# A change to a kernel

A Trainium2 kernel in raw Bass. Each change is traced through the code before it is run; then its result is given, and at the end why.

## The inputs

From the reference program:

~~~python
D_MODEL = 1024
BATCH = 1
SEQ = 512
DEPTH = 2
DEC_BATCH = 8
DEC_SEQ = 1
PAST_LEN = 1024
PAGE_SIZE = 128
N_MIXERS = 2
N_GLA_LAYERS = (DEPTH + 1) // 2
N_NSA_LAYERS = DEPTH // 2
D_FF = 4 * D_MODEL
EPS = 1e-6
GLA_HEADS = 4
GLA_DK_TOT = D_MODEL // 2
GLA_DV_TOT = D_MODEL
GLA_DK = GLA_DK_TOT // GLA_HEADS
GLA_DV = GLA_DV_TOT // GLA_HEADS
GLA_GATE_RANK = 16
GLA_TAU = 16.0
GLA_CHUNK = 64
GLA_IN = 2 * GLA_DK_TOT + 2 * GLA_DV_TOT + GLA_GATE_RANK
NSA_HEADS = 16
NSA_KV_HEADS = 4
NSA_GROUP = NSA_HEADS // NSA_KV_HEADS
HEAD_DIM = D_MODEL // NSA_HEADS
NSA_QD = NSA_HEADS * HEAD_DIM
NSA_KVD = NSA_KV_HEADS * HEAD_DIM
NSA_IN = NSA_QD + 6 * NSA_KVD + 3 * NSA_HEADS
L_CMP = 32
CMP_STRIDE = 16
CMP_HIDDEN = 4 * HEAD_DIM
L_SLC = 64
SLC_RATIO = L_SLC // CMP_STRIDE
N_SEL = 16
WINDOW = 512
NSA_QBLOCK = 64
ROT_DIM = HEAD_DIM // 4
ROPE_THETA = 500000.0
kernel_name = 'gla_nsa_hybrid_step'
~~~

The reference program's inputs, by name, type and shape:

~~~text
x_prompt: float32 [1, 512, 1024]
x_sample: float32 [8, 1, 1024]
state_gla: float32 [1, 8, 4, 128, 256]
cache_k_cmp: float32 [1, 80, 128, 4, 64]
cache_v_cmp: float32 [1, 80, 128, 4, 64]
cache_k_slc: float32 [1, 80, 128, 4, 64]
cache_v_slc: float32 [1, 80, 128, 4, 64]
cache_k_win: float32 [1, 8, 512, 4, 64]
cache_v_win: float32 [1, 8, 512, 4, 64]
page_table: int32 [8, 8]
norm_mix: float32 [2, 1024]
norm_mlp: float32 [2, 1024]
mlp_up: float32 [2, 1024, 4096]
mlp_down: float32 [2, 4096, 1024]
gla_w_in: float32 [1, 1024, 3088]
gla_w_gate2: float32 [1, 16, 512]
gla_b_gate: float32 [1, 512]
gla_g_out: float32 [1, 256]
gla_w_out: float32 [1, 1024, 1024]
nsa_w_in: float32 [1, 1024, 2608]
nsa_b_gate: float32 [1, 48]
nsa_g_q: float32 [1, 64]
nsa_g_k: float32 [1, 3, 64]
nsa_g_kcmp: float32 [1, 64]
nsa_cmp_pe: float32 [1, 2, 32, 64]
nsa_cmp_w1: float32 [1, 2, 32, 64, 256]
nsa_cmp_b1: float32 [1, 2, 256]
nsa_cmp_w2: float32 [1, 2, 256, 64]
nsa_w_out: float32 [1, 1024, 1024]
~~~

## The kernel

This version passes the check below. Parts that the changes do not touch are left out, as marked.

~~~python
import numpy as np
import concourse.bass as bass
from concourse import mybir
from contextlib import ExitStack
F32 = mybir.dt.float32
F32R = mybir.dt.float32r
BF16 = mybir.dt.bfloat16
I32 = mybir.dt.int32
ALU = mybir.AluOpType
ACT = mybir.ActivationFunctionType
AX = mybir.AxisListType
D = 1024
NP = 512
NS = 8
T = NP + NS
HT = T // 2
DC = D // 128
FF = 4 * D
FC = FF // 128
TT = NP // 128
EPS = 1e-6
NEG = -1e30
GH, DK, DV = 4, 128, 256
# ... lines 24 to 28 left out
KV, GQ = 4, 4
# ... lines 30 to 32 left out
CS = 16
# ... lines 34 to 38 left out
HH = PAST // CS
# ... lines 40 to 42 left out
PST = 5
LAG = 3
ROPED = {0, 1, 4, 5, 8, 9}
KOFF = [TT * SUB * (s * (s + 1) // 2) for s in range(NSUB + 1)]
# ... lines 47 to 50 left out
def _constant_columns():
    at = 0
# ... lines 53 to 60 left out
def _parameter_columns():
    at = 0
# ... lines 63 to 68 left out
def trunk(nc, ins, outs):
    ctx = ExitStack()
    with ctx:
# ... lines 72 to 80 left out
        at = {}
# ... lines 82 to 85 left out
        def carve(name, n):
            at[name] = (used[0], n)
            used[0] += n
            assert used[0] <= TOTAL, (name, used[0])
            return columns_of(used[0] - n, n)
        def cols(name, start, n):
            return columns_of(at[name][0] + start, n)
# ... lines 93 to 97 left out
        rstd = carve("rstd", T)
        rstd2 = carve("rstd2", T)
        eps_col = carve("eps_col", 1)
        identb = carve("identb", 64).bitcast(BF16)
        zerosb = carve("zerosb", 256).bitcast(BF16)
        used[0] = phase
        def C(name):
            a, n = CONSTS[name]
            return const[:, a:a + n]
        def P(name):
            a, n = PARAMS[name]
            return param[:, a:a + n]
        def part(name, start, *shape):
            return nc.alloc_sbuf_tensor_at(name, [128, *shape], F32R, offset=mem_base + 4 * start)
# ... lines 112 to 125 left out
        gq = carve("gq", GH * T).rearrange("p (h t) -> p h t", t=T)
        gk = carve("gk", GH * T).rearrange("p (h t) -> p h t", t=T)
        cum = carve("cum", GH * T).rearrange("p (h t) -> p h t", t=T)
        gr = carve("gr", DC * T).rearrange("p (c t) -> p c t", t=T)
        gv = carve("gv", 5 * D).rearrange("p (t n) -> p t n", n=D)
        assert used[0] == phase + 15520
        go = carve("go", DC * T).rearrange("p (c t) -> p c t", t=T)
        qe2 = carve("qe", 2 * NP).rearrange("p (s t) -> p s t", s=2)
        qp2 = carve("qp", 2 * NP).rearrange("p (s t) -> p s t", s=2)
        kd2 = carve("kd", 2 * NP).rearrange("p (s t) -> p s t", s=2)
        kp2 = carve("kp", 2 * KOFF[-1]).rearrange("p (s t) -> p s t", s=2)
# ... lines 137 to 153 stand in the diff
        sT = cols("hT", 0, 2 * D).rearrange("p (s c v) -> p s c v", s=2, c=TT)
        kdt2 = cols("hT", 2 * D, 2 * NP).rearrange("p (s c k) -> p s c k", s=2, c=TT)
        at2 = cols("hT", 3 * D, 2 * NP).rearrange("p (s c i) -> p s c i", s=2, c=TT)
        xin = cols("gr", 0, 4096).rearrange("p (t n) -> p t n", n=D)
        xins = cols("gv", 0, D)[0:NS, :]
        yout = cols("gq", 0, 4 * D).rearrange("p (t n) -> p t n", n=D)
        youts = cols("gv", 0, D)[0:NS, :]
# ... lines 161 to 186 left out
        nr2 = W(8 * T, 2 * T).rearrange("p (s t) -> p s t", s=2)
# ... lines 188 to 191 left out
        st2 = W(10 * T, 1024).rearrange("p (s n) -> p s n", s=2)
# ... lines 193 to 238 left out
        slot = [ctx.enter_context(nc.psum_tensor(f"slot{s}", [128, 2, 512], F32)) for s in range(4)]
        OUT_BANK, CMP_BANK = 4, 5
        slot += [slot[3][:, 0:1, :], slot[3][:, 1:2, :]]
        def sem(name):
            return ctx.enter_context(nc.semaphore(name))
# ... lines 244 to 250 left out
        gla_small_in = sem("gla_small_in")
        root_ready = sem("root_ready")
        bf_ready = sem("bf_ready")
# ... lines 254 to 262 left out
        heads_high_ready, ow_high_ready = sem("heads_high_ready"), sem("ow_high_ready")
# ... lines 264 to 272 left out
        gz_ready = sem("gz_ready")
        gv_ready = sem("gv_ready")
# ... lines 275 to 286 left out
        go_ready = sem("go_ready")
        s0_in = [sem(f"s0_in{g}") for g in range(2)]
        s0_scaled = sem("s0_scaled")
        s0_new = sem("s0_new")
        s0_out = [sem(f"s0_out{g}") for g in range(2)]
        od_full = sem("od_full")
        ogd_ready = sem("ogd_ready")
        qe_ready = sem("qe_ready")
        osq_ready = sem("osq_ready")
        on_ready = sem("on_ready")
# ... lines 297 to 363 left out
        def product(name, s):
            assert name not in turn
            turn[name] = (s, count[s])
            count[s] += 1
# ... lines 368 to 380 left out
        for c in range(GH):
            product(("gk", c), c % 2)
        for n in range(20):
            product(("gv", n), n % 2)
        for n in range(DC):
            product(("gr", n), n % 2)
# ... lines 387 to 398 stand in the diff
            product(("ms", 2 * layer + 1), 2)
            looped(("ff", layer), BLOCKS, [0, 1, 2, 3], PANELS)
# ... lines 401 to 417 left out
        for what, n in steps():
# ... lines 419 to 437 left out
        for what, r, sp in compression_steps():
# ... lines 439 to 474 left out
        for what, n in attention_steps():
# ... lines 476 to 505 left out
        def claim(eng, name, i=None, n=0):
            s, k = where(name, i, n)
            if not isinstance(k, int) or k > 0:
                eng.wait_ge(free[s], k)
            return slot[s], full[s]
        def await_product(eng, name, i=None, n=0):
            s, k = where(name, i, n)
            eng.wait_ge(full[s], k + 1)
            return slot[s], free[s]
# ... lines 515 to 539 left out
        def _(sp):
            assert CONSTS["ident"] == (0, 128)
            sp.dma_start(const[:, 0:128], ins["const"][:, 0:128]).then_inc(ident_in, 16)
            sp.dma_start(xins, ins["x_sample"].rearrange("b o n -> b (o n)")).then_inc(ident_in, 16)
# ... lines 544 to 547 left out
            sp.dma_start(param, ins["param"]).then_inc(consts_in, 16)
            sp.dma_start(const[:, 128:N_CONST], ins["const"][:, 128:N_CONST]).then_inc(consts_in, 16)
            def load_tile(t, s, k=None):
                k = t // 2 if k is None else k
                if not isinstance(k, int) or k > 0:
                    sp.wait_ge(tile_used[s], k)
                sp.dma_start(ring[:, s, :, :].rearrange("p c n -> p (c n)"),
                             ins["wt"][bass.ds(t, 1), :, :].rearrange("o p n -> p (o n)")
# ... lines 556 to 562 stand in the diff
                load_tile(t, t % 2)
            for g in range(2):
                sp.wait_ge(tile_used[g], TILE_GLA_OUT // 2)
# ... lines 566 to 571 stand in the diff
            def load_tiles(first, n):
                with sp.Fori(0, n // 2) as i:
                    for j in range(2):
# ... lines 575 to 577 left out
            for t in range(TILE_NSA_IN, TILE_NSA_OUT):
                load_tile(t, t % 2)
                if t == TILE_NSA_IN + 1:
                    sp.wait_ge(x_ready, X_FF0)
                    sp.dma_start(wgate.rearrange("p c n -> p (c n)"), ins["wgate"]).then_inc(nsa_small_in, 16)
                    sp.dma_start(w2.rearrange("p k c n -> p (k c n)"), ins["w2"]).then_inc(nsa_small_in, 16)
                    sp.dma_start(pages, ins["pages"]).then_inc(pages_in, 16)
                for i in {TILE_NSA_OUT - 2: range(3), TILE_NSA_OUT - 1: range(3, KINDS)}.get(t, ()):
                    sp.wait_ge(kvt_ready, 2 * i + 2)
                    for o, src in ((4 + 2 * i, kvt[:, 0:TT, 256 * i:256 * i + 256]),
                                   (5 + 2 * i, kvt[0:NS, TT, 256 * i:256 * i + 256])):
                        if o % 2 == 0:
                            dst = outs[o].rearrange("l o (t p) k d -> p (l o t) (k d)", p=128)
                        else:
                            dst = outs[o].rearrange("l b o k d -> (l b) (o k d)")
                        sp.dma_start(dst, src).then_inc(cmp_out if o in (4, 6) else kv_out, 16)
# ... lines 594 to 607 left out
            def win_load(cache, g, rows, s):
                sp.dma_start(rows, ins[cache][2 * g:2 * g + 2, :].rearrange("b (n f) -> (b n) f", n=HH)).then_inc(s, 16)
# ... lines 610 to 625 left out
        def _(pool):
            chain = [0]
            def link(ins_):
                chain[0] += 1
                ins_.then_inc(pool_chain, 1)
# ... lines 631 to 636 stand in the diff
                for s in range(NSUB):
                    w = SUB * (s + 1)
                    part = kp2[:, h % 2, KOFF[s]:KOFF[s + 1]].rearrange("p (c j) -> p c j", c=TT)
                    keys = gk[:, h, 0:NP].rearrange("p (c j) -> p c j", c=TT)[:, :, 0:w]
                    last = nc.gpsimd.tensor_tensor(part, part, keys, ALU.mult)
                last.then_inc(kp_ready, 1)
            def gla_weights_rest(n):
# ... lines 644 to 646 left out
                nc.gpsimd.tensor_tensor(gw_rest2[:, t % 2, :, columns], ring[:, t % 2, :, columns], high.bitcast(F32),
                                        ALU.subtract).then_inc(gw_rest_ready, 1)
            pool.wait_ge(wgr_high_ready, 1)
            nc.gpsimd.tensor_tensor(wgr_part[1][:, :, :], wgr, wgr_part[0][:, :, :].bitcast(F32), ALU.subtract)\
                .then_inc(wgr_rest_ready, 1)
            gla_weights_rest(0)
            for c in range(DC // 2):
                pool.wait_ge(mixed_high_ready, c + 1)
                nc.gpsimd.tensor_tensor(gh_part[1][:, c, :], hT[:, c, :], gh_part[0][:, c, :].bitcast(F32),
# ... lines 656 to 661 stand in the diff
                s, columns = (TILE_GLA_OUT + n // 4) % 2, slice(128 * (n % 4), 128 * (n % 4) + 128)
                pool.wait_ge(ow_high_ready, n + 1)
                nc.gpsimd.tensor_tensor(gw_rest2[:, s, :, columns], ring[:, s, :, columns],
                                        go_high_w[n % 4][:, :, :].bitcast(F32), ALU.subtract).then_inc(ow_rest_ready, 1)
            def out_rest(h):
                pool.wait_ge(heads_high_ready, h + 1)
# ... lines 668 to 670 left out
            for what, n in GLA_STEPS:
# ... lines 672 to 677 left out
                elif what == "nr" and n < 3:
                    pool.wait_ge(on_ready, n + 1)
                    o2, r2 = go[:, 2 * n:2 * n + 2, 0:NP], gr[:, 2 * n:2 * n + 2, 0:NP]
                    nc.gpsimd.tensor_tensor(o2, o2, r2, ALU.mult).then_inc(og_ready, 1)
                    if n == 2:
# ... lines 683 to 692 stand in the diff
                out_weights_rest(n)
            def gather(dst, cache, g, s):
                pool.indirect_dma_start(out=dst, out_offset=None, in_=ins[cache],
# ... lines 696 to 703 left out
            def projection_rest(n):
                pool.wait_ge(pw_high_ready, n + 1)
                if n == len(chunks):
                    nc.gpsimd.tensor_tensor(pw_part[0][1][:, :, 0:48], wgate, pw_part[0][0][:, :, 0:48].bitcast(F32),
                                            ALU.subtract).then_inc(pw_rest_ready, 1)
                    return
                t = TILE_NSA_IN + n // 4
                nc.gpsimd.tensor_tensor(pw_part[n % 2][1][:, :, :], ring[:, t % 2, :, 128 * (n % 4):128 * (n % 4) + 128],
                                        pw_part[n % 2][0][:, :, :].bitcast(F32), ALU.subtract).then_inc(pw_rest_ready, 1)
# ... lines 713 to 735 left out
            for r in range(10):
                nr = 128 if r % 5 < 4 else NP // CS
                pool.wait_ge(rows_in[r % 2], 16 * (r // 2 + 1))
                rows = rows16[r % 2][0:nr, :].rearrange("p (s k d) -> p k s d", s=CS, k=KV)
# ... lines 740 to 758 left out
            def scale_rows(n):
                w = 128 * (unit(n)[1] + 1)
                pool.wait_ge(weight_ready, n + 1)
                for a in range(2):
                    rows = pst[:, n % PST, a, 0:w]
# ... lines 764 to 777 left out
            for m in range(8):
# ... lines 779 to 799 left out
                rows = slc_keys if m < 4 else slc_values
# ... lines 801 to 807 left out
            pool.dma_start(outs[0].rearrange("o (t p) n -> p (o t) n", p=128), yout).then_inc(y_out, 16)
            pool.dma_start(outs[1].rearrange("b o n -> b (o n)"), youts).then_inc(y_out, 16)
            pool.wait_ge(y_out, 32)
            for g in range(2):
                pool.wait_ge(s0_out[g], 16)
# ... lines 813 to 816 left out
        def _(act):
            chain = [0]
            def link(ins_):
                chain[0] += 1
                ins_.then_inc(act_chain, 1)
                act.wait_ge(act_chain, chain[0])
            roots = [0]
            def root(out, name):
                ps, fr = await_product(act, name)
                nc.scalar.activation(halves(out), tok(ps), ACT.Sqrt, bias=eps_col).then_inc(root_ready, 1)
                roots[0] += 1
                act.wait_ge(root_ready, roots[0])
                act.sem_inc(fr, 1)
            def square(x_before, n, c):
                act.wait_ge(x_ready, x_before + c + 1)
# ... lines 832 to 838 stand in the diff
            nc.scalar.activation(wgr_part[0][:, :, :], wgr, ACT.Copy).then_inc(wgr_high_ready, 1)
            def gla_weights_high(n):
                t, columns, high = gla_weights(n)
                if n % 4 == 0:
                    act.wait_ge(tile_in[t % 2], 16 * (t // 2 + 1))
                nc.scalar.activation(high if t < 4 else high[:, :, :], ring[:, t % 2, :, columns], ACT.Copy)\
# ... lines 845 to 849 left out
            for c in range(DC):
                act.wait_ge(h_ready, c + 1)
                nc.scalar.activation(gh_part[0][:, c, :], hT[:, c, :], ACT.Copy).then_inc(mixed_high_ready, 1)
            ps, fr = await_product(act, "grank")
            nc.scalar.activation(halves(grank), ps[0:RANK, :, 0:HT], ACT.Copy).then_inc(grank_ready, 1)
            act.wait_ge(grank_ready, 1)
            act.sem_inc(fr, 1)
            for n in range(GH):
                ps, fr = await_product(act, ("gq", n))
                nc.scalar.activation(halves(gq[:, n, :]), tok(ps), ACT.Copy, scale=DK ** -0.5).then_inc(gz_ready, 1)
                act.wait_ge(gz_ready, n + 1)
# ... lines 861 to 863 left out
            for h in range(GH):
                ps, fr = await_product(act, ("gate", h))
                nc.scalar.activation(halves(cum[:, h, :]), tok(ps), ACT.Identity,
                                     bias=P("gla_b")[:, h:h + 1]).then_inc(gate_lin, 1)
                act.wait_ge(gate_lin, h + 1)
                act.sem_inc(fr, 1)
            for n in range(GH):
                ps, fr = await_product(act, ("gk", n))
                nc.scalar.activation(halves(gk[:, n, :]), tok(ps), ACT.Copy).then_inc(gz_ready, 1)
                act.wait_ge(gz_ready, GH + n + 1)
                act.sem_inc(fr, 1)
                gla_weights_high(8 + n)
            def exps_key(h):
# ... lines 877 to 879 left out
                nc.scalar.activation(kp2[:, h % 2, :], kp2[:, h % 2, :], ACT.Exp, scale=1 / TAU).then_inc(dif_exp, 1)
            def exps_query(h):
# ... lines 882 to 886 left out
                nc.scalar.activation(qe2[:, h % 2, :], cum[:, h, 0:NP], ACT.Exp, scale=1 / TAU)
                last_of = cum[:, h, 0:NP].rearrange("p (c j) -> p c j", c=TT)[:, :, 127]
                nc.scalar.activation(elast[:, h % 2, :], last_of, ACT.Exp, scale=1 / TAU).then_inc(qe_exp, 1)
            for n in range(20):
                if n == 0:
                    act.wait_ge(x_in[1], 16)
# ... lines 893 to 899 stand in the diff
                for block in {4: (12, 13), 9: (14, 15), 14: (16, 17)}.get(n, ()):
                    gla_weights_high(block)
                if n == 0:
                    link(nc.scalar.activation(logs, cum, ACT.Abs))
                elif n == 1:
                    link(nc.scalar.activation(logs, logs, ACT.Exp, scale=-1.0))
                elif n == 2:
                    nc.scalar.activation(logs, logs, ACT.Ln, bias=1.0).then_inc(gate_log, 1)
                elif n in (7, 11):
# ... lines 909 to 914 stand in the diff
                act.sem_inc(fr, 1)
                if n + 2 < DC:
                    gla_weights_high(18 + n)
            def out_weights_high(n):
                nc.scalar.activation(go_high_w[n % 4][:, :, :], ring[:, (TILE_GLA_OUT + n // 4) % 2, :,
                                                                    128 * (n % 4):128 * (n % 4) + 128],
                                     ACT.Copy).then_inc(ow_high_ready, 1)
# ... lines 922 to 927 stand in the diff
                    if h >= 2:
                        act.wait_ge(full[0], where(("u", h - 2))[1] + 1)
                    nc.scalar.activation(kdt2[:, h % 2, :, :], ps[:, 0, :].rearrange("p (c k) -> p c k", c=TT),
                                         ACT.Copy).then_inc(kt_ready, 1)
# ... lines 932 to 935 left out
                elif what == "xq":
                    exps_query(h)
# ... lines 938 to 945 stand in the diff
                    ps, fr = await_product(act, ("om", h))
                    if h >= 2:
                        act.wait_ge(on_ready, h - 1)
                    nc.scalar.activation((rstd2 if h % 2 else rstd)[:, 0:NP], ps[:, 0, :], ACT.Sqrt,
                                         bias=eps_col).then_inc(root_ready, 1)
                    roots[0] += 1
                    act.wait_ge(root_ready, roots[0])
# ... lines 953 to 959 left out
                elif what == "vb":
                    if h % 4 == 0:
                        act.wait_ge(s0_in[h // 4], 16)
                    for k in range(GH):
                        nc.scalar.activation(s0[:, h, k, :], s0[:, h, k, :], ACT.Copy,
                                             scale=edec[:, k, h:h + 1]).then_inc(s0_scaled, 1)
# ... lines 966 to 985 stand in the diff
            def projection_high(n):
                if n == len(chunks):
                    act.wait_ge(nsa_small_in, 32)
                    nc.scalar.activation(pw_part[0][0][:, :, 0:48], wgate, ACT.Copy).then_inc(pw_high_ready, 1)
# ... lines 990 to 993 left out
                nc.scalar.activation(pw_part[n % 2][0][:, :, :], ring[:, t % 2, :, 128 * (n % 4):128 * (n % 4) + 128],
                                     ACT.Copy).then_inc(pw_high_ready, 1)
            def nsa_out_weights_high(n):
                nc.scalar.activation(no_high_w[n % 4][:, :, :], ring[:, (TILE_NSA_OUT + n // 4) % 2, :,
                                                                    128 * (n % 4):128 * (n % 4) + 128],
                                     ACT.Copy).then_inc(ow_high_ready, 1)
            def feed_forward(layer, x_before):
                base = TILE_FF1 if layer else TILE_FF0
                def weights_high(i, k):
# ... lines 1003 to 1005 left out
                    nc.scalar.activation(w_part[k % 4][0][:, :, :], ring[:, s, :, 128 * (k % 4):128 * (k % 4) + 128],
                                         ACT.Copy).then_inc(w_high_ready, 1)
# ... lines 1008 to 1087 left out
            for what, r, sp in compression_steps():
# ... lines 1089 to 1104 left out
                elif what == "g":
# ... lines 1106 to 1109 left out
                    for c in range(2):
                        h2 = hid[:, c, :, :].rearrange("p m n -> p (m n)")[:, 0:rows_turned]
                        src = ps[:, c, 0:rows_turned] if g < 4 else ps[:, 1, 128 * c:128 * c + 128]
                        ins_ = nc.scalar.activation(h2, src, ACT.Gelu_apprx_tanh,
                                                    bias=hid_bias[:, 2 * kv + c:2 * kv + c + 1])
# ... lines 1115 to 1244 left out
        def _(dve):
            chain = [0]
            def link(ins_):
                chain[0] += 1
                ins_.then_inc(dve_chain, 1)
                dve.wait_ge(dve_chain, chain[0])
            roots = [0]
            def reciprocal_root(out):
                roots[0] += 1
                dve.wait_ge(root_ready, roots[0])
                link(nc.vector.reciprocal(out, out))
# ... lines 1256 to 1278 left out
            nc.vector.tensor_copy(identb, C("ident")).then_inc(bf_ready, 1)
# ... lines 1280 to 1300 left out
            def decay_exponents(h):
# ... lines 1302 to 1313 left out
                for s in range(NSUB):
                    w = SUB * (s + 1)
                    ref = SUB * s + SUB // 2 - 1
                    part = kp2[:, h % 2, KOFF[s]:KOFF[s + 1]].rearrange("p (c j) -> p c j", c=TT)
# ... lines 1318 to 1329 left out
            def causal(h):
                ps, fr = await_product(dve, ("at", h))
# ... lines 1332 to 1350 left out
                dve.wait_ge(st_ready, h + 1)
                dve.sem_inc(fr, 1)
            for h in range(2):
# ... lines 1354 to 1359 stand in the diff
                elif what == "db":
                    decay_keys(n)
                elif what == "dq":
                    decay_queries(n)
                elif what == "at":
# ... lines 1365 to 1367 left out
                elif what == "vb":
                    ps, fr = await_product(dve, ("vb", n))
                    vb = ps.rearrange("p a (h v) -> p (a h) v", h=2)
                    for h in range(GH):
                        dve.wait_ge(s0_scaled, GH * n + h + 1)
                        nc.vector.scalar_tensor_tensor(s0[:, n, h, :], vb[:, h, :], gk[:, h, NP + n:NP + n + 1],
                                                       s0[:, n, h, :], ALU.mult, ALU.add).then_inc(s0_new, 1)
                    dve.wait_ge(s0_new, GH * (n + 1))
                    dve.sem_inc(fr, 1)
                elif what == "nr":
                    scale = (rstd2 if n % 2 else rstd)[:, 0:NP]
                    reciprocal_root(scale)
                    for v in range(2):
# ... lines 1381 to 1397 stand in the diff
            dve.wait_ge(heads_high_ready, 5)
            nc.vector.tensor_tensor(go_part[1][:, 2 * GH - 2:2 * GH, 0:NP], o_last,
                                    go_part[0][:, 2 * GH - 2:2 * GH, 0:NP].bitcast(F32), ALU.subtract)\
                .then_inc(go_rest_ready["last_head"], 1)
            def add_to_x(name, before, layer):
                for c in range(DC):
# ... lines 1404 to 1408 left out
                    nc.vector.tensor_scalar(gx2[:, c % 2, :], xT[:, c, :],
                                            P("norm")[:, DC * (2 * layer + 1) + c:DC * (2 * layer + 1) + c + 1],
                                            None, ALU.mult).then_inc(gx_ready, 1)
                    add_squares(2 * layer + 1, c)
                    dve.wait_ge(h_high_ready, DC * layer + c + 1)
                    nc.vector.tensor_tensor(h_part[1][:, c, :], gx2[:, c % 2, :], h_part[0][:, c, :].bitcast(F32),
                                            ALU.subtract).then_inc(h_rest_ready, 1)
# ... lines 1416 to 1472 left out
            def add_rotated(n):
                kind, j = chunks[n]
                dve.wait_ge(cos_ready, turned[n] + 1)
                if kind == "q":
                    dst = nq[:, j, :]
                elif j < 4:
                    dst = z4[:, n % 4, :]
                else:
                    dst = nk[:, {4: 0, 5: 1, 8: 2, 9: 3}[j], :]
# ... lines 1482 to 1514 left out
                    link(nc.vector.tensor_copy(x[:, s, 512:514], cols("zerosb", 0, 2)))
# ... lines 1516 to 1660 left out
            link(nc.vector.tensor_tensor(fold, C("ident")[:, 0:32], C("ident")[:, 32:64], ALU.add))
            link(nc.vector.tensor_tensor(fold, fold, C("ident")[:, 64:96], ALU.add))
            link(nc.vector.tensor_tensor(fold, fold, C("ident")[:, 96:128], ALU.add))
# ... lines 1664 to 1756 left out
        def _(pe):
            mm = nc.tensor.matmul
            ident = C("ident")
# ... lines 1760 to 1810 left out
            for n in range(20):
# ... lines 1812 to 1814 left out
                rows = 128 if t < TT else NS
                ps, fu = claim(pe, ("gv", n))
                for k in range(DC):
                    high, rest = gw_high2[:, q % 2, k, :], gw_rest2[:, q // 2, k, 256 * (q % 2):256 * (q % 2) + 256]
                    for hp, w in ((0, high), (0, rest), (1, high)):
                        last = mm(ps[0:rows, 0, 0:256], gh_part[hp][:, k, 128 * t:128 * t + rows], w,
                                  start=k == 0 and w is high and hp == 0, stop=k == DC - 1 and hp == 1)
                last.then_inc(fu, 1)
                if n % 10 == 9:
# ... lines 1824 to 1838 stand in the diff
                if what == "kt":
                    pe.wait_ge(gdec_ready, h + 1)
                    ps, fu = claim(pe, ("kt", h))
                    for c in range(TT):
                        last = nc.tensor.transpose(ps[:, 0, 128 * c:128 * c + 128], kd2[:, h % 2, 128 * c:128 * c + 128], ident)
                    last.then_inc(fu, 1)
                elif what == "at":
# ... lines 1846 to 1851 stand in the diff
                            i0 = 128 * c + SUB * s
                            last = mm(ps[0:w, 0, i0:i0 + SUB], kp2[:, h % 2, KOFF[s] + w * c:KOFF[s] + w * c + w],
                                      qp2[:, h % 2, i0:i0 + SUB], start=False, stop=c == TT - 1 and s == NSUB - 1,
                                      skip_group_check=True)
# ... lines 1856 to 1863 left out
                elif what == "o":
# ... lines 1865 to 1868 left out
                    for v in range(2):
                        for c in range(TT):
# ... lines 1871 to 1873 left out
                            if c:
                                last = mm(o, sT[:, h % 2, c - 1, 128 * v:128 * v + 128],
                                          qe2[:, h % 2, 128 * c:128 * c + 128], start=False, stop=True)
                    last.then_inc(fu, 1)
                elif what == "vb":
                    if h:
# ... lines 1880 to 1900 stand in the diff
                    if n == 0 and k == 0:
                        pe.wait_ge(go_rest_ready["heads"], 3)
                        pe.wait_ge(go_rest_ready["decode"], 1)
# ... lines 1904 to 1907 left out
                split_products(ps, (go_high_w[n % 4], gw_rest2[:, t % 2, :, columns]), go_part, wait).then_inc(fu, 1)
# ... lines 1909 to 1929 left out
            for what, n in steps():
# ... lines 1931 to 1948 left out
                elif what == "gates":
                    pe.wait_ge(z_ready, len(chunks) + 1)
                    ps, fu = claim(pe, ("gates", 0))
                    for t in range(5):
                        rows = 128 if t < TT else NS
# ... lines 1954 to 2038 left out
            for what, n in attention_steps():
                if what == "cs":
# ... lines 2041 to 2043 left out
                    mm(sc, identb, hidden_b[:, t:t + 1, :].to_broadcast([128, 2 * GQ, CW]), start=True, stop=False,
                       skip_group_check=True)
# ... lines 2046 to 2138 left out
            for n, (g, half) in enumerate(jobs):
# ... lines 2140 to 2148 left out
                for o in range(2):
                    for p in range(2):
                        r = 64 * o + 32 * p
                        keys = kt4[n % 2][p].rearrange("q (s b n) -> q s b n", s=8, b=2)
                        last = mm(out[r:r + 32, :], lq4[:, p, 2 * g + o, :], keys[:, :, o, :], start=g == 0, stop=g == 3,
                                  skip_group_check=True)
# ... lines 2155 to 2158 left out
            parts = [sslw[:, HH * s:HH * s + 128] for s in range(CS + 1)] + \
# ... lines 2160 to 2221 left out
def constants():
# ... lines 2223 to 2225 left out
    parts = [np.eye(128, dtype=np.float32), tri,
# ... lines 2227 to 2238 left out
    parts.append(np.where(turns, np.where((d < half)[:, None], -1, 1) * np.sin(angle), 0).astype(np.float32))
    parts.append((p[:, None] // GQ == p[None, :] // GQ).astype(np.float32))
    parts.append((p[:, None] // 64 + 2 * (p[:, None] // 8 % 4) == np.arange(NS)[None, :]).astype(np.float32))
    parts.append(np.broadcast_to(np.arange(2, NBLK - 1, dtype=np.float32), (128, NBLK - 3)))
    parts.append((p % (PAGE // CS)).astype(np.float32)[:, None])
    q = np.arange(NP).reshape(TT, 128).T
# ... lines 2245 to 2253 stand in the diff
    a = {k: np.asarray(v) for k, v in inputs.items()}
    def tiles(m):
        k, n = m.shape
        return m.reshape(k // 1024, 8, 128, n // 512, 512).transpose(0, 3, 2, 1, 4).reshape(-1, 128, 4096)
    def skinny(m):
        return np.ascontiguousarray(m.reshape(8, 128, -1).transpose(1, 0, 2).reshape(128, -1))
# ... lines 2260 to 2276 left out
    const, sel = constants()
# ... lines 2278 to 2294 left out
    maps, ins = {}, {}
    for name, v in arrays.items():
        v = np.ascontiguousarray(v)
        maps[f"in_{name}"] = v
        ins[name] = nc.dram_tensor(f"in_{name}", v.shape, mybir.dt.from_np(v.dtype), kind="ExternalInput").ap()
# ... lines 2300 to 2302 left out
    outs = [nc.dram_tensor(f"out_{i:02d}", s, F32, kind="ExternalOutput").ap() for i, s in enumerate(shapes)]
# ... lines 2304 to 2306 left out
~~~

## The check

Each version is built for the chip and then run in the instruction-level simulator with its race detector on. The run must end, and the outputs must be finite and agree with the reference within bounds. A version can fail by a data race, a semaphore race, a deadlock, NaN or inf, wrong values, a read of memory that it has not written, or a refusal by the build. The simulator fills memory that was never written with NaN and refuses most reads of bytes that still belong to an earlier tile.

## Change 1, to the kernel above

~~~diff
--- before.py
+++ after.py
@@ -137,17 +137,25 @@
         grank = carve("grank", T)[0:RANK, :]
         gw2 = carve("gw2", GH * DK)[0:RANK, :]
         wgr = carve("wgr", DC * RANK).rearrange("p (c n) -> p c n", n=RANK)
-        sel = carve("sel", NS * 128)[0:NS, :].rearrange("b (s p) -> b s p", s=NS)
+        carve("sel", NS * 128)
         elast = carve("elast", 2 * TT).rearrange("p (s c) -> p s c", s=2)
         edec = carve("edec", GH * NS).rearrange("p (h b) -> p h b", h=GH)
         logs = cols("kp", 0, GH * T).rearrange("p (h t) -> p h t", t=T)
         osq = carve("osq", 2 * NP).rearrange("p (v t) -> p v t", v=2)
+        qm = carve("qm", GH * NS * NS).rearrange("p (h x) -> p h x", h=GH)
+        od_rows = carve("od_rows", DV)
+        osq_d = carve("osq_d", 2 * GH * NS)
+        rstd_d = carve("rstd_d", GH * NS)
+        gvd = carve("gvd", D)[0:NS, :]
         s0 = ring.rearrange("p s c n -> p (s c n)").rearrange("p (b h v) -> p b h v", b=NS, h=GH)
         gh_part = [part("gh_high", at["go"][0], DC, T), part("gh_rest", at["hT"][0], DC, T)]
         gw_high2 = part("gw_high", at["gr"][0], 2, DC, 256)
         gw_high_r = [part("gw_high_r0", at["osq"][0], DC, 128), part("gw_high_r1", at["grank"][0], DC, 128)]
         gw_rest2 = part("gw_rest", at["ring"][0], 2, DC, 512)
         wgr_part = [part("wgr_high", at["cum"][0], DC, RANK), part("wgr_rest", at["wgr"][0], DC, RANK)]
+        sel_part = part("sel_part", at["sel"][0], NS, 128)[0:40, :, :]
+        sel_in = cols("qe", 0, NS * 128)[0:40, :]
+        gvd_part = part("gvd_part", at["gv"][0] + 4 * D, D)
         go_part = [part("go_high", at["qp"][0], DC, T), part("go_rest", at["go"][0], DC, T)]
         go_high_w = [part(f"go_w_high{j}", at[name][0], DC, 128) for j, name in enumerate(("grank", "qe", "sel", "osq"))]
         assert at["kp"][0] + at["kp"][1] >= at["qp"][0] + DC * T
@@ -387,12 +395,11 @@
         GLA_STEPS = [(word[:2].strip("0123456789"), int(word[-1])) for word in
                      ("kt0 at0 vb0 da2 u0 xp2 kt1 at1 db2 st0 "
                       "o0 vb1 u1 xq2 dq2 sq0 om0 nr0 vb2 da3 xp3 st1 "
-                      "o1 kt2 at2 db3 vb3 u2 xq3 sq1 om1 nr1 kt3 at3 dq3 vb4 st2 "
-                      "o2 vb5 u3 sq2 om2 nr2 vb6 st3 o3 sq3 om3 vb7 nr3").split()]
+                      "o1 kt2 at2 db3 vb3 u2 xq3 sq1 om1 vb4 nr1 kt3 at3 dq3 vb5 st2 "
+                      "o2 vb6 u3 vb7 sq2 om2 dd0 nr2 dt0 st3 o3 dm0 sq3 om3 nr3").split()]
         for what, n in GLA_STEPS:
-            if what in ("kt", "at", "u", "o", "om", "vb"):
-                product((what, n), {"at": 3, "u": 0, "o": 1}.get(what, 2))
-        product("omd", 3)
+            if what in ("kt", "at", "u", "o", "om", "vb", "dt", "dm"):
+                product((what, n), {"at": 3, "u": 0, "o": 1, "dm": 3}.get(what, 2))
         for n in range(DC):
             product(("gout", n), n % 2)
         def mlp_products(layer):
@@ -556,7 +563,7 @@
                              if not isinstance(t, int) else ins["wt"][t, :, :]).then_inc(tile_in[s], 16)
             sp.dma_start(wgr.rearrange("p c n -> p (c n)"), ins["wgr"]).then_inc(gla_small_in, 16)
             sp.dma_start(gw2, ins["gw2"]).then_inc(gla_small_in, 16)
-            sp.dma_start(sel.rearrange("b s p -> b (s p)"), ins["sel"]).then_inc(gla_small_in, 16)
+            sp.dma_start(sel_in, ins["sel"]).then_inc(gla_small_in, 16)
             for t in range(2):
                 load_tile(t, t)
             for t in range(2, TILE_GLA_OUT):
@@ -566,6 +573,9 @@
                 sp.dma_start(s0[:, 4 * g:4 * g + 4, :, :], ins["state"][4 * g:4 * g + 4, :, :, :].rearrange("b h k v -> k b h v"))\
                     .then_inc(s0_in[g], 16)
             for g in range(2):
+                sp.wait_ge(s0_new, GH * NS // 2 * (g + 1))
+                sp.dma_start(outs[3].rearrange("l b h k v -> k (l b) h v")[:, 4 * g:4 * g + 4, :, :],
+                             s0[:, 4 * g:4 * g + 4, :, :]).then_inc(s0_out[g], 16)
                 sp.wait_ge(s0_out[g], 16)
                 sp.wait_ge(od_full, g + 1)
                 load_tile(TILE_GLA_OUT + g, g)
@@ -631,6 +641,8 @@
                 pool.wait_ge(pool_chain, chain[0])
             nc.gpsimd.memset(eps_col, EPS).then_inc(bf_ready, 1)
             nc.gpsimd.memset(cols("zerosb", 0, 256), 0.0).then_inc(bf_ready, 1)
+            nc.gpsimd.memset(gvd_part[:, :].bitcast(F32), 0.0).then_inc(bf_ready, 1)
+            nc.gpsimd.memset(cols("qm", 0, GH * NS * NS), 0.0).then_inc(bf_ready, 1)
             def decay_keys(h):
                 pool.wait_ge(dif_exp, h + 1)
                 pool.wait_ge(gz_ready, 2 * GH)
@@ -656,6 +668,9 @@
                                         ALU.subtract).then_inc(mixed_rest_ready[0], 1)
             for n in range(1, 6 * 4):
                 gla_weights_rest(n)
+                if n == 4:
+                    pool.wait_ge(gla_small_in, 48)
+                    nc.gpsimd.tensor_copy(sel_part[:, :, :].rearrange("b s p -> b (s p)"), sel_in).then_inc(bf_ready, 1)
                 if n in (13, 15):
                     decay_keys((n - 13) // 2)
             def out_weights_rest(n):
@@ -683,10 +698,6 @@
                         out_weights_rest(0)
                         out_rest(0)
                         out_rest(1)
-                elif what == "vb" and n % 4 == 3:
-                    pool.wait_ge(s0_new, GH * (n + 1))
-                    pool.dma_start(outs[3].rearrange("l b h k v -> k (l b) h v")[:, n - 3:n + 1, :, :],
-                                   s0[:, n - 3:n + 1, :, :]).then_inc(s0_out[n // 4], 16)
             out_weights_rest(1)
             out_rest(2)
             for n in range(2, DC):
@@ -832,7 +843,7 @@
                 if DC * n + c >= 2:
                     act.wait_ge(sum_ready, DC * n + c - 1)
                 nc.scalar.activation(sqt2[:, c % 2, :], xT[:, c, :], ACT.Square).then_inc(sq_ready, 1)
-            act.wait_ge(bf_ready, 3)
+            act.wait_ge(bf_ready, 5)
             for c in range(DC):
                 square(0, 0, c)
             act.wait_ge(gla_small_in, 48)
@@ -893,7 +904,7 @@
                 t = n % 5
                 rows = 128 if t < TT else NS
                 ps, fr = await_product(act, ("gv", n))
-                dst = gv[0:rows, t, 256 * (n // 5):256 * (n // 5) + 256]
+                dst = (gv[:, t, :] if t < TT else gvd)[:, 256 * (n // 5):256 * (n // 5) + 256]
                 nc.scalar.activation(dst, ps[0:rows, 0, 0:256], ACT.Copy).then_inc(gv_ready, 1)
                 act.wait_ge(gv_ready, n + 1)
                 act.sem_inc(fr, 1)
@@ -909,6 +920,8 @@
                     exps_query(n // 8)
                 elif n in (8, 13):
                     exps_key(n // 9)
+                elif n == 19:
+                    nc.scalar.activation(gvd_part[0:NS, :], gvd, ACT.Copy).then_inc(gv_ready, 1)
             for n in range(DC):
                 ps, fr = await_product(act, ("gr", n))
                 link(nc.scalar.activation(halves(gr[:, n, :]), tok(ps), ACT.Silu))
@@ -922,6 +935,12 @@
             def out_high(h):
                 nc.scalar.activation(go_part[0][:, 2 * h:2 * h + 2, 0:NP], go[:, 2 * h:2 * h + 2, 0:NP], ACT.Copy)\
                     .then_inc(heads_high_ready, 1)
+            def root_d():
+                ps, fr = await_product(act, ("dm", 0))
+                nc.scalar.activation(rstd_d, ps[:, 0, 0:GH * NS], ACT.Sqrt, bias=eps_col).then_inc(root_ready, 1)
+                roots[0] += 1
+                act.wait_ge(root_ready, roots[0])
+                act.sem_inc(fr, 1)
             for what, h in GLA_STEPS:
                 if what == "kt":
                     ps, fr = await_product(act, ("kt", h))
@@ -938,8 +957,23 @@
                 elif what == "o":
                     ps, fr = await_product(act, ("o", h))
                     nc.scalar.activation(go[:, 2 * h:2 * h + 2, 0:NP], ps[:, :, :], ACT.Copy).then_inc(go_ready, 1)
-                    act.wait_ge(go_ready, h + 1)
+                    act.wait_ge(go_ready, h + 1 + (h == GH - 1))
                     act.sem_inc(fr, 1)
+                elif what == "dd":
+                    act.wait_ge(od_full, 2)
+                    nc.scalar.activation(od_rows, slot[3][:, 1, 0:DV], ACT.Copy).then_inc(ogd_ready, 1)
+                elif what == "dt":
+                    ps, fr = await_product(act, ("dt", 0))
+                    od = ps[:, 0, 0:DV].rearrange("p (v h x) -> p h v x", v=2, h=GH)[:, :, :, 0:NS]
+                    nc.scalar.activation(go[:, :, NP:T].rearrange("p (h v) b -> p h v b", v=2), od, ACT.Copy)\
+                        .then_inc(go_ready, 1)
+                    nc.scalar.activation(osq_d.rearrange("p (v h b) -> p h v b", v=2, b=NS), od, ACT.Square)\
+                        .then_inc(osq_ready, 1)
+                    act.wait_ge(go_ready, GH)
+                    act.wait_ge(osq_ready, GH)
+                    act.sem_inc(fr, 1)
+                elif what == "dm":
+                    root_d()
                 elif what == "sq":
                     nc.scalar.activation(osq, go[:, 2 * h:2 * h + 2, 0:NP], ACT.Square).then_inc(osq_ready, 1)
                 elif what == "nr":
@@ -966,20 +1000,9 @@
             out_weights_high(1)
             act.wait_ge(og_ready, 3)
             out_high(2)
-            act.wait_ge(od_full, 2)
-            od = slot[3][:, 1, 0:DC * NS].rearrange("p (b c) -> p c b", b=NS)
-            nc.scalar.activation(go[:, :, NP:T], od, ACT.Copy).then_inc(go_ready, 1)
-            nc.scalar.activation(osq[:, 0, 0:DC * NS].rearrange("p (c b) -> p c b", b=NS), od, ACT.Square)\
-                .then_inc(osq_ready, 1)
-            ps, fr = await_product(act, "omd")
+            act.wait_ge(ogd_ready, 2)
+            nc.scalar.activation(go_part[0][:, :, NP:T], go[:, :, NP:T], ACT.Copy).then_inc(heads_high_ready, 1)
             out_weights_high(2)
-            act.wait_ge(on_ready, GH)
-            nc.scalar.activation(rstd[:, 0:GH * NS], ps[:, 0, 0:GH * NS], ACT.Sqrt, bias=eps_col).then_inc(root_ready, 1)
-            roots[0] += 1
-            act.wait_ge(root_ready, roots[0])
-            act.sem_inc(fr, 1)
-            act.wait_ge(ogd_ready, 1)
-            nc.scalar.activation(go_part[0][:, :, NP:T], go[:, :, NP:T], ACT.Copy).then_inc(heads_high_ready, 1)
             act.wait_ge(og_last_ready, 1)
             out_high(3)
             out_weights_high(3)
@@ -1354,6 +1377,12 @@
                 decay_exponents(h)
                 decay_keys(h)
                 decay_queries(h)
+            dve.wait_ge(gv_ready, 21)
+            nc.vector.tensor_tensor(gvd_part[32:32 + NS, :], gvd, gvd_part[0:NS, :].bitcast(F32), ALU.subtract)\
+                .then_inc(gv_ready, 1)
+            dve.wait_ge(bf_ready, 5)
+            dve.wait_ge(gz_ready, GH)
+            nc.vector.tensor_copy(qm[:, :, 0:NS * NS:NS + 1], gq[:, :, NP:T]).then_inc(gv_ready, 1)
             for what, n in GLA_STEPS:
                 if what == "da":
                     decay_exponents(n)
@@ -1381,17 +1410,17 @@
                         last = nc.vector.scalar_tensor_tensor(go[:, 2 * n + v, 0:NP], go[:, 2 * n + v, 0:NP],
                                                               P("gla_g")[:, v:v + 1], scale, ALU.mult, ALU.mult)
                     last.then_inc(on_ready, 1)
-            scale = rstd[:, 0:GH * NS]
+                elif what == "dm":
+                    reciprocal_root(rstd_d)
+                    by_head = go[:, :, NP:T].rearrange("p (h v) b -> p h v b", v=2)
+                    for v in range(2):
+                        last = nc.vector.scalar_tensor_tensor(by_head[:, :, v, :], by_head[:, :, v, :], P("gla_g")[:, v:v + 1],
+                                                              rstd_d.rearrange("p (h b) -> p h b", b=NS), ALU.mult, ALU.mult)
+                    link(last)
+                    nc.vector.tensor_tensor(go[:, :, NP:T], go[:, :, NP:T], gr[:, :, NP:T], ALU.mult).then_inc(ogd_ready, 1)
             o_last, r_last = go[:, 2 * GH - 2:2 * GH, 0:NP], gr[:, 2 * GH - 2:2 * GH, 0:NP]
             dve.wait_ge(on_ready, GH)
             nc.vector.tensor_tensor(o_last, o_last, r_last, ALU.mult).then_inc(og_last_ready, 1)
-            reciprocal_root(scale)
-            by_head = go[:, :, NP:T].rearrange("p (h v) b -> p h v b", v=2)
-            for v in range(2):
-                last = nc.vector.scalar_tensor_tensor(by_head[:, :, v, :], by_head[:, :, v, :], P("gla_g")[:, v:v + 1],
-                                                      scale.rearrange("p (h b) -> p h b", b=NS), ALU.mult, ALU.mult)
-            link(last)
-            nc.vector.tensor_tensor(go[:, :, NP:T], go[:, :, NP:T], gr[:, :, NP:T], ALU.mult).then_inc(ogd_ready, 1)
             dve.wait_ge(heads_high_ready, 4)
             nc.vector.tensor_tensor(go_part[1][:, :, NP:T], go[:, :, NP:T], go_part[0][:, :, NP:T].bitcast(F32),
                                     ALU.subtract).then_inc(go_rest_ready["decode"], 1)
@@ -1824,15 +1853,13 @@
                     pe.wait_ge(fu, where(("gv", n))[1] + 1)
                     pe.sem_inc(tile_used[q // 2], 1)
             gla_products("gr", 4 * 4, DC)
-            pe.wait_ge(bf_ready, 3)
-            pe.wait_ge(gv_ready, 20)
+            pe.wait_ge(bf_ready, 6)
+            pe.wait_ge(gv_ready, 23)
             def decode_out(b):
+                pe.wait_ge(s0_new, GH * b + GH)
                 for h in range(GH):
-                    pe.wait_ge(s0_new, GH * b + h + 1)
-                    for v in range(2):
-                        n = DC * b + 2 * h + v
-                        last = mm(slot[3][:, 1, n:n + 1], s0[:, b, h, 128 * v:128 * v + 128], gq[:, h, NP + b:NP + b + 1],
-                                  start=True, stop=True)
+                    last = mm(slot[3][32 * h:32 * h + NS, 1, 0:DV], qm[:, h, NS * b:NS * b + NS], s0[:, b, h, :],
+                              start=False, stop=b == NS - 1, skip_group_check=True)
                 if b % 4 == 3:
                     last.then_inc(od_full, 1)
             for what, h in GLA_STEPS:
@@ -1846,6 +1873,8 @@
                     pe.wait_ge(kp_ready, h + 1)
                     ps, fu = claim(pe, ("at", h))
                     mm(ps[:, 0, :], identb, zerosb, start=True, stop=False, skip_group_check=True)
+                    if h == 0:
+                        mm(ps[:, 1, :], identb, zerosb, start=True, stop=False, skip_group_check=True)
                     for c in range(TT):
                         for s in range(NSUB):
                             w = SUB * (s + 1)
@@ -1880,21 +1909,29 @@
                         decode_out(h - 1)
                     ps, fu = claim(pe, ("vb", h))
                     for a in range(2):
-                        last = mm(ps[:, a, :], sel[:, h, :], gv[0:NS, TT, 512 * a:512 * a + 512], start=True, stop=True)
+                        last = mm(ps[:, a, :], sel_part[:, h, :], gvd_part[0:40, 512 * a:512 * a + 512], start=True, stop=True)
+                    last.then_inc(fu, 1)
+                elif what == "dd":
+                    decode_out(NS - 1)
+                elif what == "dt":
+                    ps, fu = claim(pe, ("dt", 0))
+                    pe.wait_ge(ogd_ready, 1)
+                    for v in range(2):
+                        last = nc.tensor.transpose(ps[:, 0, 128 * v:128 * v + 128], od_rows[:, 128 * v:128 * v + 128], ident)
+                    last.then_inc(fu, 1)
+                elif what == "dm":
+                    pe.wait_ge(osq_ready, GH)
+                    ps, fu = claim(pe, ("dm", 0))
+                    for v in range(2):
+                        last = mm(ps[:, 0, 0:GH * NS], C("mean_v"), osq_d[:, GH * NS * v:GH * NS * v + GH * NS],
+                                  start=v == 0, stop=v == 1)
                     last.then_inc(fu, 1)
                 elif what == "om":
-                    pe.wait_ge(osq_ready, h + 1)
+                    pe.wait_ge(osq_ready, h + 1 + (h == GH - 1))
                     ps, fu = claim(pe, ("om", h))
                     for v in range(2):
                         last = mm(ps[:, 0, :], C("mean_v"), osq[:, v, :], start=v == 0, stop=v == 1)
                     last.then_inc(fu, 1)
-            decode_out(NS - 1)
-            pe.wait_ge(osq_ready, GH + 1)
-            ps, fu = claim(pe, "omd")
-            squares_d = osq[:, 0, 0:DC * NS].rearrange("p (h v b) -> p h v b", v=2, b=NS)
-            for v in range(2):
-                last = mm(ps[:, 0, 0:GH * NS], C("mean_v"), squares_d[:, :, v, :], start=v == 0, stop=v == 1)
-            last.then_inc(fu, 1)
             for n in range(DC):
                 t, columns = TILE_GLA_OUT + n // 4, slice(128 * (n % 4), 128 * (n % 4) + 128)
                 def wait(k):
@@ -2245,9 +2282,10 @@
     end = CS * np.arange(CW) + 2 * CS - 1
     end[NBP:] = NP
     parts.append(np.where(end[None, None, :] <= q[:, :, None], 0, NEG).astype(np.float32).reshape(128, -1))
-    sel = np.zeros((NS, NS, 128), np.float32)
+    sel = np.zeros((40, NS, 128), np.float32)
     sel[np.arange(NS), np.arange(NS)] = 1
-    return np.concatenate(parts, 1), sel.reshape(NS, -1)
+    sel[np.arange(NS) + 32, np.arange(NS)] = 1
+    return np.concatenate(parts, 1), sel.reshape(40, -1)
 def kernel(**inputs):
     from concourse import bacc
     from concourse.bass_utils import run_bass_kernel_spmd
~~~

### Trace

1. Hunks in order.
 - Carves: `sel` becomes bare space. New `qm` (256 words), `od_rows` (256), `osq_d` (64), `rstd_d` (32), `gvd` (1024). New views are `sel_part`, `sel_in` over `qe`, and `gvd_part` over gv's fifth row block.
 - `GLA_STEPS` gains dd0, dt0, dm0. Products `dt` on slot 2 and `dm` on slot 3 replace `omd`.
 - SP loads `sel_in`, and now stores the state itself.
 - Pool gains two memsets and the sel copy, and loses the state store.
 - ACT: bf_ready wait of 5, `gvd` destination, `gvd_part` copy, steps dd, dt, dm.
 - DVE: rest of `gvd`, scatter into `qm`, step dm.
 - PE: waits of 6 and 23, row-form `decode_out`, zeroing of slot[3] bank 1, K=40 selection.
 - Host: `sel` has 40 rows.

2. Space. Growth is 256+256+64+32+1024 = 1632 words, 6528 bytes per partition. `TOTAL` and the base are left out, so the sum cannot be formed; an assert guards it.

3. Does `sel_in` fit and survive? `qe` has 2*512 = 1024 words and `NS * 128` = 1024. The first printed writer of `qe2` is `exps_query` at gv trip n=7. Trip 7 needs q=1, whose rests come from Pool blocks after the sel copy at Pool's n=4. Each Pool core does its share in order, so a later block's completion implies the copy's. The DMA completes before Pool's `wait_ge(gla_small_in, 48)`. Any early hidden tenant of `qe` cannot be seen.

4. `bf_ready`: one from DVE (identb), four Pool memsets, then the sel copy as the sixth. Could ACT's wait for 5 be met by the copy instead of identb? The copy follows Pool's wait on `wgr_high_ready`, which ACT raises after its wait for 5. So the five are exactly identb and the memsets. DVE's wait for 5 follows gv_ready 21, hence ACT's. PE's 6 is the full total.

5. `gvd_part`: the memset covers 128 partitions at gv + 4096. `xins` lies in gv's first 1024 words, so there is no overlap. ACT writes `gvd` at n=4, 9, 14, 19, waits for gv_ready 20, then copies rows 0 to 7, making 21. DVE waits for 21 and writes rows 32 to 39 from two inputs that both start at partition 0, making 22. The `qm` copy makes 23, which PE awaits. Rows 8 to 31 stay zero, and `sel` there is zero too. PE contracts 40 rows: high plus rest. All bytes are written.

6. Is F32R data written through `.bitcast(F32)` by a memset legal? The other F32R operands seen are produced with F32R outputs; this memset writes the bytes as F32. Zero is exact in either form, so values cannot suffer. A builder rule on the producer's dtype would bite here; the Trainium skill does not say one exists. This remains open, as risk H. The sel copy itself has an F32R output.

7. `qm[:, :, 0:64:9]` names columns 0, 9, ..., 63, which is 8b+b. Slice `NS * b` to `NS * b + NS` holds query b at column b and zeros elsewhere. b=0 fills row 0 of each head's 8-row output; b=3 fills row 3; b=7 row 7. The output is slot[3] partitions 32h to 32h+7, 256 fp32 columns, start partition in {0,32,64,96}, which is a legal column tile.

8. Accumulation: every matmul has `start=False`. At at0, `mm(ps[:, 1, :], identb, zerosb, start=True)` writes zeros and sets the bits over all quadrants of bank 1. decode_out(0) comes later, in vb1. Does any other start hit bank 1? at1 to at3 and dm start in `ps[:, 0, ...]`, a different bank, and the skill's PSUM page confines the clearing to one bank. Rows outside the heads' eights are zeros, so ACT's full read at dd is written and finite. ACT reads after od_full 2, raised by the last matmul of b=7, so no bank collision.

9. Layout: row 32h+b, column 128v+d transposes to partition d, column 128v+32h+b. `"p (v h x) -> p h v x"` with x=32 cut to 8 gives h, v, b. `osq_d` is (v h b), so dm's slices of 32 at 32v hold (h b). `rstd_d` is (h b). These match.

10. Counts on ACT. go_ready: o0 to o2 make 3, dt makes 4 and waits for `GH`, o3 makes 5 and waits for h+1+1 = 5. osq_ready: sq0 to sq2 make 3, dt 4, sq3 5. PE's dm waits for 4, om3 for 5. root_ready: om0, om1, om2, dm, om3 on ACT; DVE takes nr0, nr1, nr2, dm, nr3 in the same order. ogd_ready: dd 1, DVE dm 2; PE's dt waits for 1 and ACT's high copy for 2.

11. Slot turns. Slot 2: kt0 vb0 kt1 vb1 om0 vb2 kt2 vb3 om1 vb4 kt3 vb5 vb6 vb7 om2 dt om3, issued by PE in that order, each freed by one consumer. Slot 3: at0 to at3, dm as fifth, freed by `root_d`.

12. Deadlock over the end: PE vb7, om2 (needs ACT sq2), dd (needs s0_new 32 from DVE vb7). ACT passes vb7 and sq2, then dd waits for od_full 2, then nr2 frees om2. PE's dt claims slot 2, has ogd 1, and transposes. ACT dt frees it. DVE does nr2, Pool st3, and PE o3 runs; PE dm has osq 4; ACT o3, dm, sq3, nr3 follow. DVE dm then nr3. No cycle.

13. State store: SP waits for s0_new 16, stores half 0, waits for s0_out[0] 16 and od_full 1, then loads the output tile. PE read half 0 before decode_out(3)'s increment. Half 1 uses 32 and od_full 2. Pool's removed waits are replaced by these; its final wait on both s0_out still matches one increment of 16 each.

14. Reused bytes: `sel` becomes `go_high_w[2]` only in `out_weights_high(2)`, after vb7 was freed. `qe` becomes weights after ACT saw o3. `osq` is overwritten after og_last, past om3. The decode part of `go` is touched by dt, then DVE dm after the dm root, then ACT after ogd 2.

15. Weighing: no ordering, count or layout fault was found. The riskiest new access is the accumulation in slot[3] bank 1, closed by the `if h == 0` zero matmul. What remains is the build: the F32 memset feeding an F32R operand, and the unseen space total. The forecast is a pass, with H as the main alternative.

Verdict before the run: it passes the check (chance of passing: 73 in 100).

### Result

The version passed the check. It also gave the right result on a Trainium2 chip.

## Why change 1 passed

A near version read memory that it had not written, or went out of bounds:

~~~text
RuntimeError: Attempt to read data for sbuf tensor sel_part_69 (id: 31) accessed memory that's potentially conflicting with
  - phase (line 77, 
~~~

From that version to this one:

~~~diff
--- before.py
+++ after.py
@@ -138,5 +138,5 @@
         gw2 = carve("gw2", GH * DK)[0:RANK, :]
         wgr = carve("wgr", DC * RANK).rearrange("p (c n) -> p c n", n=RANK)
-        sel = carve("sel", NS * 128)[0:40, :]
+        carve("sel", NS * 128)
         elast = carve("elast", 2 * TT).rearrange("p (s c) -> p s c", s=2)
         edec = carve("edec", GH * NS).rearrange("p (h b) -> p h b", h=GH)
@@ -155,4 +155,5 @@
         wgr_part = [part("wgr_high", at["cum"][0], DC, RANK), part("wgr_rest", at["wgr"][0], DC, RANK)]
         sel_part = part("sel_part", at["sel"][0], NS, 128)[0:40, :, :]
+        sel_in = cols("qe", 0, NS * 128)[0:40, :]
         gvd_part = part("gvd_part", at["gv"][0] + 4 * D, D)
         go_part = [part("go_high", at["qp"][0], DC, T), part("go_rest", at["go"][0], DC, T)]
@@ -563,5 +564,5 @@
             sp.dma_start(wgr.rearrange("p c n -> p (c n)"), ins["wgr"]).then_inc(gla_small_in, 16)
             sp.dma_start(gw2, ins["gw2"]).then_inc(gla_small_in, 16)
-            sp.dma_start(sel, ins["sel"]).then_inc(gla_small_in, 16)
+            sp.dma_start(sel_in, ins["sel"]).then_inc(gla_small_in, 16)
             for t in range(2):
                 load_tile(t, t)
@@ -641,5 +642,5 @@
             nc.gpsimd.memset(eps_col, EPS).then_inc(bf_ready, 1)
             nc.gpsimd.memset(cols("zerosb", 0, 256), 0.0).then_inc(bf_ready, 1)
-            nc.gpsimd.memset(cols("gv", 4 * D, D), 0.0).then_inc(bf_ready, 1)
+            nc.gpsimd.memset(gvd_part[:, :].bitcast(F32), 0.0).then_inc(bf_ready, 1)
             nc.gpsimd.memset(cols("qm", 0, GH * NS * NS), 0.0).then_inc(bf_ready, 1)
             def decay_keys(h):
@@ -668,4 +669,7 @@
             for n in range(1, 6 * 4):
                 gla_weights_rest(n)
+                if n == 4:
+                    pool.wait_ge(gla_small_in, 48)
+                    nc.gpsimd.tensor_copy(sel_part[:, :, :].rearrange("b s p -> b (s p)"), sel_in).then_inc(bf_ready, 1)
                 if n in (13, 15):
                     decay_keys((n - 13) // 2)
@@ -1850,5 +1854,5 @@
                     pe.sem_inc(tile_used[q // 2], 1)
             gla_products("gr", 4 * 4, DC)
-            pe.wait_ge(bf_ready, 5)
+            pe.wait_ge(bf_ready, 6)
             pe.wait_ge(gv_ready, 23)
             def decode_out(b):
~~~

The easiest place to break was the selection operand of the `vb` matmuls. They read `sel_part` and `gvd_part`, F32R tensors made by `part(...)` over bytes that `carve` and `cols` also reach.

The deciding rule comes from the message: the simulator refuses most reads of one named tensor where another name's data lies, this matmul operand's among them. In the near version the DMA filled `sel`, a carved view, and no instruction wrote `sel_part`. The refusal names `sel_part_69` against `phase`. The text is cut there, so the writer is likely that DMA.

Here SP loads `sel_in`, parked in the `qe` space, and Pool's `tensor_copy(sel_part..., sel_in)` writes the bytes under the name PE reads. It raises `bf_ready` to 6, for which PE waits: identb, four memsets, the copy.

`gvd_part` had the same fault waiting. The near memset wrote `cols("gv", 4 * D, D)`, while PE reads rows 0 to 39. ACT writes rows 0 to 7 and DVE rows 32 to 39, so rows 8 to 31 had only the `phase` name. The memset through `gvd_part[:, :].bitcast(F32)` covers them. That second refusal was not run. The near version on a chip was not run.

The trace in hindsight. The forecast was right. Steps 3 to 5 carried the case: the copy into `sel_part` is the sixth `bf_ready`, and `gvd_part` rows 8 to 31 come from the memset. They checked time, counts and bytes, though, and never said that the name of the writer matters, which is what the near run turns on. Step 15 ranked the accumulation in slot[3] bank 1 as the riskiest access instead. The pass settles step 6's doubt about an F32 memset feeding an F32R operand, and step 2's space total, which rested on the left-out `TOTAL`. It also settles, for the simulator, step 3's unseen earlier tenant of `qe`.

To carry over. When a change makes an engine read a second named tensor laid over carved space, check for every row read that some instruction writes it through that tensor's own name first, and that the reader waits for it.
